# A change to a kernel

A Trainium2 kernel in raw Bass. Each change is traced through the code before it is run; then its result is given, and at the end why.

## The inputs

From the reference program:

~~~python
D_MODEL = 1024
BATCH = 1
SEQ = 128
DEPTH = 1
DEC_BATCH = 1
DEC_SEQ = 128
PAST_LEN = 128
GRID_W = 64
EPS = 1e-6
SSM_WIDTH = D_MODEL // 2
SSM_GROUP = 16
SSM_GROUPS = SSM_WIDTH // SSM_GROUP
SSM_STATE = 64
MLA_HEADS = 8
QK_NOPE = 64
QK_ROPE = 32
V_DIM = 64
Q_RANK = 384
KV_RANK = 256
MLA_WIDTH = MLA_HEADS * V_DIM
MIX_WIDTH = SSM_WIDTH + MLA_WIDTH
IN_WIDTH = SSM_WIDTH + Q_RANK + KV_RANK + QK_ROPE
IN_SPLITS = (SSM_WIDTH, SSM_WIDTH + Q_RANK, SSM_WIDTH + Q_RANK + KV_RANK)
ROPE_BASE = 10000.0
Q_BLOCK = 128
N_KEYS = 128
N_EXPERTS = N_KEYS * N_KEYS
PEER_HEADS = 8
PEER_TOPK = 16
KEY_DIM = 128
TOKEN_BLOCK = 128
kernel_name = "hymba_s5_mla_peer_prefix_dit"
F32 = jnp.float32
~~~

The reference program's inputs, by name, type and shape:

~~~text
x_prompt: float32 [1, 128, 1024]
x_sample: float32 [1, 128, 1024]
c: float32 [1, 1024]
cache_ckv: float32 [1, 1, 128, 256]
cache_krope: float32 [1, 1, 128, 32]
state_ssm: float32 [1, 1, 2, 2, 32, 64]
c_ctx: float32 [1024]
w_mod: float32 [1, 1024, 6144]
b_mod: float32 [1, 6144]
norm1: float32 [1, 1024]
w_in: float32 [1, 1024, 1184]
ssm_lam_re: float32 [1, 2, 32, 64]
ssm_lam_im: float32 [1, 2, 32, 64]
ssm_log_dt: float32 [1, 2, 32]
ssm_b_re: float32 [1, 2, 32, 64, 16]
ssm_b_im: float32 [1, 2, 32, 64, 16]
ssm_c_re: float32 [1, 2, 32, 16, 64]
ssm_c_im: float32 [1, 2, 32, 16, 64]
ssm_d: float32 [1, 512]
w_glu: float32 [1, 512, 512]
q_norm: float32 [1, 384]
w_uq: float32 [1, 384, 768]
kv_norm: float32 [1, 256]
w_uk: float32 [1, 256, 512]
w_uv: float32 [1, 256, 512]
w_out: float32 [1, 1024, 1024]
norm2: float32 [1, 1024]
w_query: float32 [1, 1024, 2048]
sub_keys: float32 [1, 8, 2, 128, 128]
u_table: float32 [1, 16384, 1024]
v_table: float32 [1, 16384, 1024]
final_norm: float32 [1024]
~~~

## The kernel

This version passes the check below. Parts that the changes do not touch are left out, as marked.

~~~python
import math
from contextlib import ExitStack
import numpy as np
import concourse.bass as bass
from concourse import mybir
F32 = mybir.dt.float32
U32 = mybir.dt.uint32
ALU = mybir.AluOpType
ACT = mybir.ActivationFunctionType
AX = mybir.AxisListType
P = 128
G = 2
D = 1024
KD = D // P
# ... lines 15 to 25 left out
QKV = QR + ROPE + KVR
HEADS = 8
QK = NOPE + ROPE
SCALE = QK ** -0.5
PH, TOPK, NKEYS = 8, 16, 128
HI = PH * 2
PICKS = PH * TOPK
BATCH = 4
# ... lines 34 to 39 stand in the diff
MAGIC = 12582912.0
INV_2PI = 1.0 / (2.0 * math.pi)
C1 = 6.28125
# ... lines 43 to 49 stand in the diff
PAGES += [("mod2a.0", 15), ("out1.1", 14), ("out0.0", 2), ("mod2a.1", 8), ("out1.0", 13), ("mod2a.2", 9), ("mod2a.3", 15), ("query0.0", 8), ("query0.1", 9)]
PAGES += [(f"mod2b.{i}", (15, 3)[i % 2]) for i in range(4)]
PAGES += [("query1.0", LATE2), ("query1.1", LATE), ("query2.0", 1), ("query2.1", 14), ("query3.0", 8), ("query3.1", 9)]
# ... lines 53 to 64 stand in the diff
    for pick in range(PICKS * G):
        if pick in arriving:
            queue.insert(0, (arriving[pick], None))
        page_, prior = queue.pop(0)
        rows.append(page_)
        before.append(prior)
        count[page_] = count.get(page_, 0) + 1
        uses.append(count[page_])
        if pick - 2 in ADDED:
            queue.append((rows[pick - 2], pick - 2))
        if pick not in ADDED and (page_ != 15 or pick >= 45):
            queue.append((page_, pick))
    return rows, before, uses
ADDED = [2, 5, 9, 13] + list(range(41, 96, 4))
def summed_rank(pick):
    return pick + 1 - added_rank(pick)
def added_rank(pick):
    return sum(p <= pick for p in ADDED)
# ... lines 83 to 109 left out
def layer(nc, x_prompt, x_sample, consts_in, powers_in, w_mod01, w_mod2, b_mod, w_in_u, w_in_qkv, bmat, cmat,
          w_glu, w_uq, kv_norm, w_ukv, w_out, w_query, keys, uv_table,
          final_norm, cache_ckv, cache_krope,
          y_prompt, y_sample, new_ckv, new_krope, new_ssm):
    plan = bank_plan()
    ROW, ROW_BEFORE, ROW_USE = row_plan()
    with ExitStack() as ctx:
        def sb(name, shape, dt=F32):
            return ctx.enter_context(nc.sbuf_tensor(name, shape, dt))
        def sem(name):
            return ctx.enter_context(nc.semaphore(name))
        WIN0 = 8 * PAGE
        Y0 = WIN0 + 128 + 4096
        Z0 = Y0 + 2 * DT * 6 * SP_
        TAB0 = Z0 + 2 * 4 * 8 * 2 * SL
        U0 = TAB0 + 2 * DT * SL
        MEM = U0 + 1024
        TOK1 = 15 * PAGE
# ... lines 128 to 133 stand in the diff
        mixT = hT
        modrow = sb("modrow", [P, 3, 512])
        brow = sb("brow", [P, 512])
        scol = sb("scol", [P, KD, 32])
        krope = sb("krope", [P, 3, ROPE])
        cqT1 = sb("cqT1", [P, QR])
        ones0 = sb("ones0", [P, 2 * SL])
# ... lines 141 to 147 stand in the diff
            cut[name] = consts[:, at:at + n]
            at += n
        ccol = cut["ccol"].rearrange("p (k g) -> p k g", k=KD)
        lam_sb, dcol, n1col, n2col, qncol, kvcol = (cut[k] for k in ("lam", "dcol", "n1col", "n2col", "qncol", "kvcol"))
        h0_sb = cut["h0"].rearrange("p (r a g) -> p r a g", r=2, g=G)
# ... lines 153 to 157 left out
        def part(n):
            o[0] += n
            return small[:, o[0] - n:o[0]]
        msx, rstd = part(2), part(2)
        ms_a, rstd_a = part(4), part(4)
        ms_2, rstd_2 = part(2), part(2)
        ms_f, rstd_f = part(2), part(2)
        rad4 = part(DT)
        hlast = part(2 * DT)
# ... lines 167 to 178 stand in the diff
            o[0] += n
            return mem[:, o[0] - n:o[0]]
        tops = part(64).rearrange("p (i n) -> p i n", i=4)
        topi = part(64).bitcast(U32).rearrange("p (i n) -> p i n", i=4)
        topf = part(64).rearrange("p (i n) -> p i n", i=4)
        best = part(UP).rearrange("p (a n) -> p a n", a=2)
        pos = part(UP).bitcast(U32).rearrange("p (a n) -> p a n", a=2)
# ... lines 186 to 191 stand in the diff
        o = [6 * PAGE]
        def early(n):
            o[0] += n
            return mem[:, o[0] - n:o[0]]
# ... lines 196 to 223 left out
        rt = mem[:, 11 * PAGE:11 * PAGE + 512].rearrange("p (i a d) -> p i a d", i=2, a=HEADS)
        far = mem[:, 6 * PAGE:8 * PAGE]
# ... lines 226 to 252 left out
        g2b = late[:, 2048:4096].rearrange("p (g n) -> p g n", g=G)
        fnb, out2 = late[:, 4096:5120], late[:, 5120:6144]
        keys_sb = page(10).rearrange("p (i n) -> p i n", i=HI)
        s_sb = [late[:, 4096 + 512 * u:4608 + 512 * u] for u in range(4)] + [yb[:, 1536:2048]]
        s_sb += [late[:, 512 * u:512 * u + 512] for u in range(UNITS - 5)]
# ... lines 258 to 261 left out
        diag = page(12)[:, 0:DEEP * P].rearrange("p (k n) -> p k n", k=DEEP)
        root_diag = [diag[:, DEEP - 1, :], cqT1[:, 0:P]]
        def row_of(pick):
            return page(ROW[pick])
        filled = [sem(f"bank{b}_filled") for b in range(8)]
        emptied = [sem(f"bank{b}_emptied") for b in range(8)]
        landed = {p: sem(f"page{p}_landed") for p in (0, 1, 2, 3, 4, 5, 6, 7, 8, 9, 13, 14, 15, LATE, LATE2)}
        uq_tail_in = sem("uq_tail_in")
        mod_used = sem("mod_used")
        consts_here, powers_in_, x_in, b_in, c_in, brow_in, late_in = (
            sem(n) for n in ("consts_here", "powers_here", "x_in", "b_in", "c_in", "brow_in", "late_in"))
        kvb_in, keys_in, fn_in, cache_in = (sem(n) for n in ("kvb_in", "keys_in", "fn_in", "cache_in"))
        act_step, dve_step, pool_step, pool_set = sem("act_step"), sem("dve_step"), sem("pool_step"), sem("pool_set")
        silu_ready, dt_ready, lrp_ready, mag_ready, arg_ready, sine_ready, coef_used = (
            sem(n) for n in ("silu_ready", "dt_ready", "lrp_ready", "mag_ready", "arg_ready", "sine_ready", "coef_used"))
        angle_ready, tab_ready, xpow_ready, x0_ready, lag0_ready, ypow_ready = (
            sem(n) for n in ("angle_ready", "tab_ready", "xpow_ready", "x0_ready", "lag0_ready", "ypow_ready"))
        sqx_ready, rstdx_ready, xn_ready = sem("sqx_ready"), sem("rstdx_ready"), sem("xn_ready")
        cols_ready = sem("cols_ready")
        sqa_ready, rstda_ready, latent_ready, ckv_ready, krope_ready = (
            sem(n) for n in ("sqa_ready", "rstda_ready", "latent_ready", "ckv_ready", "krope_ready"))
        rad4_ready, dec_ready, bu_ready, bu_used, prod_ready, v_ready, g_ready, qd_ready, qp_ready, last_ready = (
            sem(n) for n in ("rad4_ready", "dec_ready", "bu_ready", "bu_used", "prod_ready", "v_ready", "g_ready",
                             "qd_ready", "qp_ready", "last_ready"))
        sum_ready, out_used, cols2_ready, rootd_ready = (sem(n) for n in ("sum_ready", "out_used", "cols2_ready", "rootd_ready"))
        qkv_used, first_ready = sem("qkv_used"), sem("first_ready")
        ut_in, toep_in = ([sem(f"{n}_in{c}") for c in range(NC)] for n in ("ut", "toep"))
        y_ready, ysb_ready, ysh_ready, y_read, yg_ready, ygh_ready, ssm_ready = (
            sem(n) for n in ("y_ready", "ysb_ready", "ysh_ready", "y_read", "yg_ready", "ygh_ready", "ssm_ready"))
        q_ready, k_ready, nb_ready, exp_ready, rr_ready, probs_ready = (
            sem(n) for n in ("q_ready", "k_ready", "nb_ready", "exp_ready", "rr_ready", "probs_ready"))
        g1_ready, sq2_ready, rstd2_ready, h2_ready, g2_ready = (
            sem(n) for n in ("g1_ready", "sq2_ready", "rstd2_ready", "h2_ready", "g2_ready"))
        scores_ready, best_ready, gexp_ready, idx_ready, gates_ready = (
            sem(n) for n in ("scores_ready", "best_ready", "gexp_ready", "idx_ready", "gates_ready"))
        row_landed = {p: sem(f"row{p}_landed") for p in sorted(set(ROW))}
        dots_ready, gel_ready, wts_ready, diag_ready, row_free, row_added = (
# ... lines 299 to 306 stand in the diff
            return psum[:, plan[name][0], :]
        def wait_filled(eng, name):
            b, n = plan[name]
            eng.wait_ge(filled[b], n)
# ... lines 311 to 327 left out
        SRC |= {f"mod2{s}.{i}": w_mod2["ab".index(s), i] for s in "ab" for i in range(4)}
        SRC |= {f"in_u.{i}": w_in_u[:, PAGE * i:PAGE * i + PAGE] for i in range(2)}
        SRC |= {f"qkv.{i}": w_in_qkv[:, 3 * QKV * i:min(3 * i + 3, KD) * QKV] for i in range(3)}
        SRC |= {"uq": w_uq[:, 0:1920], "ukv": w_ukv, "glu": w_glu}
        SRC |= {f"out{n}.{i}": w_out[n][:, PAGE * i:PAGE * i + PAGE] for n in range(2) for i in range(2)}
        SRC |= {f"query{n}.{i}": w_query[n][:, PAGE * i:PAGE * i + PAGE] for n in range(4) for i in range(2)}
# ... lines 334 to 337 left out
        def _(sp):
            def wait_used(name):
                if name in MOD:
                    sp.wait_ge(mod_used, MOD.index(name) + 1)
                else:
                    wait_filled(sp, LAST_USE[name])
            def load(name):
# ... lines 345 to 349 left out
                sp.dma_start(page(at_)[:, 0:src.shape[1]], src).then_inc(landed[at_], 16)
            def inputs_to_chunks(c):
                wait_emptied(sp, f"u_{c}")
                for j in range(4):
                    sp.dma_start(ut[:, c, j, :], us[32 * j:32 * j + 32, :, c, :]).then_inc(ut_in[c], 16)
            def kernel_windows(c):
                wait_emptied(sp, "K")
                for j in range(4):
                    rows = kern[32 * j:32 * j + 32, c, :]
                    windows = bass.AP(rows.tensor, rows.offset, [list(rows.ap[0]), [SP_, STEP], [1, STEP * SP_]])
                    sp.dma_start(toep[:, c, j, :], windows).then_inc(toep_in[c], 16)
            sp.dma_start(consts[:, :], consts_in).then_inc(consts_here, 16)
            sp.dma_start(powers.rearrange("p a k -> p (a k)"), powers_in).then_inc(powers_in_, 16)
            sp.dma_start(bm.rearrange("p r a q -> p (r a q)"), bmat).then_inc(b_in, 16)
            for k in range(2):
                load(f"mod0.{k}")
            sp.dma_start(x[:, 0, :], x_prompt).then_inc(x_in, 16)
            sp.dma_start(x[:, 1, :], x_sample).then_inc(x_in, 16)
            for k in range(2, 6):
                load(f"mod0.{k}")
            sp.wait_ge(pool_set, 1)
            sp.dma_start(brow[0:12, :], b_mod).then_inc(brow_in, 16)
            load("mod0.6")
            load("mod0.7")
            sp.dma_start(cm.rearrange("p r a q -> p (r a q)"), cmat).then_inc(c_in, 16)
            load("in_u.0")
            load("in_u.1")
            sp.dma_start(krope[:, 1, :], cache_krope).then_inc(late_in, 16)
            wait_filled(sp, "xT_0_1")
            sp.dma_start(kvb, kv_norm.to_broadcast([P, KVR])).then_inc(kvb_in, 16)
# ... lines 380 to 383 left out
            sp.wait_ge(coef_used, 1)
            load("uq")
            sp.dma_start(page(0)[:, 1344:1728], w_uq[:, 1920:2304]).then_inc(uq_tail_in, 16)
# ... lines 387 to 395 left out
            sp.wait_ge(last_ready, 2 * NC)
            load("mod2a.0")
            sp.wait_ge(y_ready, 2)
            load("out1.1")
            load("out0.0")
            sp.wait_ge(y_ready, NC)
            for n in range(ORDER["mod2a.1"], ORDER["mod2b.0"]):
                load(PAGES[n][0])
            sp.dma_start(page(10), keys).then_inc(keys_in, 16)
            wait_filled(sp, "at0")
            sp.dma_start(att[1].ckvn[:, 0, :], cache_ckv).then_inc(cache_in, 16)
# ... lines 407 to 410 left out
            sp.wait_ge(sq2_ready, 1)
            load("query1.1")
            load("mod2b.3")
            for n in range(ORDER["query2.0"], len(PAGES)):
                load(PAGES[n][0])
            sp.wait_ge(best_ready, 8)
# ... lines 417 to 425 stand in the diff
        def _(pe):
            def start(name):
                b, n = plan[name]
                if n > 1:
# ... lines 430 to 461 left out
            def pair_step(s, i):
                name, j0 = f"mq2{s}", 2 * "ab".index(s)
# ... lines 464 to 496 left out
            def input_weights(c):
                if c == 0:
                    pe.wait_ge(xpow_ready, 1)
                for r in range(2):
                    out = start(f"W_{c}_{r}")
                    for a in range(8):
                        for e in range(2):
                            es = slice(64 * e, 64 * e + 64)
# ... lines 505 to 529 left out
            def s5_in(u):
# ... lines 531 to 535 left out
                for r in range(2):
                    for a in range(8):
                        d, j = a // 4, a % 4
                        for e in range(2):
                            es = slice(64 * e, 64 * e + 64)
# ... lines 541 to 544 left out
            def y_local(u):
# ... lines 546 to 549 left out
                for j in range(4):
                    for e in range(2):
                        es = slice(64 * e, 64 * e + 64)
                        pe.matmul(out[es, 64 * j:64 * j + 64], toep[es, u, j, :], ut[es, u, j, :], start=j == 0, stop=False,
                                  tile_position=(64 * e, 64 * e))
            def y_carried(u):
                pe.wait_ge(sum_ready, 2 * u + 2)
                out = psum[:, 4 + u % 2, :]
                for j in range(4):
                    for d in range(2):
                        a = 4 * d + j
                        for r in range(2):
                            for e in range(2):
                                es = slice(64 * e, 64 * e + 64)
# ... lines 564 to 668 left out
            def out_projection(g, half, ks, first=False, last=False):
                name = f"mix_{g}_{half}"
                out = start(name) if first else bank(name)
                for i, k in enumerate(ks):
                    arrived(f"out{half}.{k // 4}")
                    mixed = ygh[:, 1, k, :] if g and k < 4 else mixT[:, k, P * g:P * g + P]
                    mm = pe.matmul(out, mixed, weight(f"out{half}.{k // 4}", 512, 4)[:, k % 4, :],
                                   start=first and i == 0, stop=last and i == len(ks) - 1)
                if last:
# ... lines 678 to 737 left out
                score_parts(f"sc_0_0{'ab'[half]}", 0, range(2 * half, 2 * half + 2))
            def accumulate(pick):
                g, first, last = pick // PICKS, pick % PICKS == 0, pick % PICKS == PICKS - 1
                if first:
# ... lines 742 to 749 stand in the diff
                        finish(mm, f"acc_{g}_{half}")
                if not last:
                    mm.then_inc(row_free, 1)
                elif g == 0:
# ... lines 754 to 832 left out
            out_projection(0, 0, range(4), last=True)
            columns_turned()
            out_projection(0, 1, range(4), last=True)
# ... lines 836 to 854 left out
            for pick in range(PICKS * G):
# ... lines 856 to 883 left out
                elif pick == 41:
                    out_projection(1, 0, range(6, 8), last=True)
                elif pick in (42, 43):
                    out_projection(1, 1, range(2 * pick - 80, 2 * pick - 78), last=pick == 43)
# ... lines 888 to 921 left out
                if pick not in ADDED:
                    accumulate(pick)
        @block.scalar
        def _(act):
# ... lines 926 to 1064 left out
            def first_query(half):
                name, two = f"qry_0_0{'ab'[half]}", slice(2 * half, 2 * half + 2)
                evacuate(qryT[:, two, :], bank(name).rearrange("p (i n) -> p i n", i=4)[:, two, :], name)
            def first_scored(half):
                name, two = f"sc_0_0{'ab'[half]}", slice(256 * half, 256 * half + 256)
                evacuate(s_sb[0][:, two], bank(name)[:, two], name)
                wait_emptied(act, name)
                act.sem_inc(scores_ready, 1)
            def soft_exp(found, lo, n_):
                act.wait_ge(best_ready, found)
# ... lines 1075 to 1082 stand in the diff
                    step(act.activation(inner, s_, ACT.Square, scale=math.sqrt(CUBE)))
                    step(act.activation(inner, inner, ACT.Identity, scale=s_, bias=s_))
                    step(act.activation(inner, inner, ACT.Tanh, scale=ROOT))
                    step(act.activation(half_dot, s_, ACT.Copy, scale=0.5))
                    act.activation(gel[:, cut_], inner, ACT.Identity, scale=half_dot, bias=half_dot).then_inc(gel_ready, 1)
                else:
# ... lines 1089 to 1096 stand in the diff
                act.wait_ge(wts_ready, pick + 1)
                if pick >= DEEP and pick - DEEP not in ADDED:
                    act.wait_ge(row_free, summed_rank(pick - DEEP))
                act.activation(diag[:, slot, :], ident, ACT.Copy, scale=wts[:, cut_]).then_inc(diag_ready, 1)
            act.wait_ge(consts_here, 16)
# ... lines 1102 to 1189 left out
            for pick in range(PICKS * G):
# ... lines 1191 to 1218 left out
                elif pick in BY_TANH:
                    two = 2 * BY_TANH.index(pick)
# ... lines 1221 to 1255 left out
                elif pick == 86:
                    scored(1, 3)
                elif pick in (104, 105, 106, 107):
                    spread_evac("g2", (pick - 104) // 2, pick % 2, g2b[:, (pick - 104) // 2, :], g2_ready)
# ... lines 1260 to 1272 stand in the diff
            def step(ins):
                n[0] += 1
                ins.then_inc(pool_step, 1)
                pool.wait_ge(pool_step, n[0])
# ... lines 1277 to 1282 left out
            step(pool.tensor_tensor(pair_sel.rearrange("p (j g) -> p j g", j=2), ident[:, 0:64].rearrange("p (j c) -> p j c", j=2)[:, :, 0:G],
                                    ident[:, 64:128].rearrange("p (j c) -> p j c", j=2)[:, :, 0:G], ALU.add))
# ... lines 1285 to 1287 left out
            def inverse_root(out, src, width, sem_, count, signal):
                pool.wait_ge(sem_, count)
                for lo, hi, w in width:
                    step(pool.tensor_scalar(src[:, lo:hi], src[:, lo:hi], 1.0 / w, EPS, ALU.mult, ALU.add))
                pool.tensor_tensor(out, src, half_neg[:, 0:src.shape[1]], ALU.pow).then_inc(signal, 1)
            inverse_root(rstd, msx, [(0, 2, D)], sqx_ready, 2, rstdx_ready)
# ... lines 1294 to 1300 left out
            for e in range(2):
                es = slice(64 * e, 64 * e + 64)
# ... lines 1303 to 1310 left out
            def s5_sums(u):
# ... lines 1312 to 1319 left out
                for r, op in ((0, ALU.add), (1, ALU.subtract)):
# ... lines 1321 to 1323 left out
            def s5_turns(u):
# ... lines 1325 to 1327 left out
                for r in range(2):
                    pool.wait_ge(qp_ready, 2 * u + 2)
                    pool.tensor_tensor(view(u, r), view(u, r), view(u, 2 + r), ALU.add).then_inc(sum_ready, 1)
            def s5_last(u):
                pool.wait_ge(sum_ready, 2 * u + 2)
                hl = hlast.rearrange("p (d r c j) -> p d r c j", d=2, r=2, c=NC)
# ... lines 1334 to 1339 stand in the diff
                    else:
                        wait_filled(pool, "at1")
                elif page_ == 3:
                    pool.wait_ge(mod_used, MOD.index("mod2b.3") + 1)
                elif page_ in (4, 5):
                    pool.wait_ge(qkv_used, page_ - 3)
                elif page_ in (2, 13):
                    pool.wait_ge(out_used, 1 + (2, 13).index(page_))
                elif page_ == 0:
                    wait_filled(pool, "q_1_1")
                elif page_ in (6, 7):
                    pool.wait_ge(sq2_ready, 2)
                elif page_ in (1, 14):
# ... lines 1353 to 1355 left out
            def gather(pick):
                if pick == 0:
                    pool.wait_ge(first_ready, 1)
                elif pick == 1 or pick % BATCH == 0:
                    pool.wait_ge(idx_ready, pick // BATCH + 1)
                if ROW_BEFORE[pick] is None:
                    available(ROW[pick], pick)
                elif ROW_BEFORE[pick] in ADDED:
# ... lines 1364 to 1369 stand in the diff
            for u in range(NC):
                if u + 1 < NC:
                    s5_sums(u + 1)
                if u == 1:
# ... lines 1374 to 1380 left out
            inverse_root(rstd_2[:, 0:1], ms_2[:, 0:1], [(0, 1, D)], sq2_ready, 1, rstd2_ready)
            for pick in range(PICKS * G):
                gather(pick)
                if pick == 4:
                    inverse_root(rstd_a[:, 2:4], ms_a[:, 2:4], [(0, 1, QR), (1, 2, KVR)], sqa_ready, 4, rstda_ready)
                if pick == 53:
# ... lines 1387 to 1397 stand in the diff
            step(pool.tensor_scalar(ms_f[:, 1:2], ms_f[:, 1:2], 1.0 / D, ms_low, ALU.mult, ALU.add))
            pool.tensor_tensor(rstd_f[:, 1:2], ms_f[:, 1:2], half_neg[:, 0:1], ALU.pow).then_inc(rstdf_ready, 1)
        @block.vector
        def _(dve):
# ... lines 1402 to 1406 left out
            def tt(out, a, b, op):
                step(dve.tensor_tensor(out, a, b, op))
# ... lines 1409 to 1412 left out
            tt(lr, lre, dtv, ALU.mult)
            dve.wait_ge(powers_in_, 16)
            dve.tensor_tensor(mag, powers, by_power(lr), ALU.mult).then_inc(lrp_ready, 1)
            tt(turns, lim, dtv, ALU.mult)
            step(dve.tensor_scalar(kturn, turns, INV_2PI, MAGIC, ALU.mult, ALU.add))
            step(dve.tensor_scalar(kturn, kturn, MAGIC, None, ALU.subtract))
            step(dve.scalar_tensor_tensor(turns, kturn, -C1, turns, ALU.mult, ALU.add))
            step(dve.scalar_tensor_tensor(turns, kturn, -C2, turns, ALU.mult, ALU.add))
            step(dve.tensor_scalar(turns, turns, INV_2PI, None, ALU.mult))
            def wrap(s, c, ready):
                step(dve.tensor_scalar(c, s, MAGIC, MAGIC, ALU.add, ALU.subtract))
                tt(s, s, c, ALU.subtract)
                dve.scalar_tensor_tensor(c, s, -1.0, s, ALU.mult, ALU.max).then_inc(ready, 1)
            tt(sang, powers, by_power(turns), ALU.mult)
            wrap(sang, cang, arg_ready)
            tt(t0, lre, lre, ALU.mult)
            tt(t1, lim, lim, ALU.mult)
            tt(t0, t0, t1, ALU.add)
# ... lines 1431 to 1433 left out
            tt(cang, cang, mag, ALU.mult)
            tt(sang, sang, mag, ALU.mult)
            step(dve.tensor_scalar(am1, cang[:, :, 8], -1.0, None, ALU.add))
            tt(t0, am1, lre, ALU.mult)
            tt(t1, sang[:, :, 8], lim, ALU.mult)
            tt(t0, t0, t1, ALU.add)
            tt(fre, t0, rden, ALU.mult)
            tt(t0, sang[:, :, 8], lre, ALU.mult)
            tt(t1, am1, lim, ALU.mult)
            tt(t0, t0, t1, ALU.subtract)
            tt(fim, t0, rden, ALU.mult)
# ... lines 1445 to 1447 left out
            tt(cre, ar4, wide(fre), ALU.mult)
            tt(ct, ai4, wide(fim), ALU.mult)
            tt(cre, cre, ct, ALU.subtract)
            tt(cim, ai4, wide(fre), ALU.mult)
            tt(ct, ar4, wide(fim), ALU.mult)
            tt(cim, cim, ct, ALU.add)
# ... lines 1454 to 1462 left out
            for r, op in ((0, ALU.subtract), (1, ALU.add)):
                tt(xrow[:, r], by_row(bm, r), steps_back(cre), ALU.mult)
                tt(sparer, by_row(bm, 1 - r), steps_back(cim), ALU.mult)
# ... lines 1466 to 1471 left out
            tt(tabs[:, 1, :, :], turns.unsqueeze(2).to_broadcast([P, DT, SL]), chunk_no.unsqueeze(1).to_broadcast([P, DT, SL]), ALU.mult)
            s_, c_ = tabs[:, 1, :, :], tabs[:, 0, :, :]
            step(dve.tensor_scalar(c_, s_, MAGIC, MAGIC, ALU.add, ALU.subtract))
            wait_filled(dve, "mcol")
            mc = bank("mcol").rearrange("p (q j c) -> p c q j", q=4, j=4)
            for half in range(2):
                ks = slice(4 * half, 4 * half + 4)
                step(dve.scalar_tensor_tensor(acol[:, :, ks], mc[:, 0:G, :, 2 + half], 1.0,
                                              n1col[:, ks].unsqueeze(1).to_broadcast([P, G, 4]), ALU.add, ALU.mult))
# ... lines 1481 to 1484 left out
            for g in range(G):
                for k in range(4):
                    ins = dve.tensor_scalar(hT[:, k, P * g:P * g + P], bank(f"xT_{g}_0")[:, P * k:P * k + P],
                                            acol[:, g, k:k + 1], bcol[:, g, k:k + 1], ALU.mult, ALU.add)
                    if k == 3:
                        empties(ins, f"xT_{g}_0")
            tt(s_, s_, c_, ALU.subtract)
# ... lines 1492 to 1495 left out
            tt(ya, mat(cm, 0), lag_re, ALU.mult)
            tt(spare, mat(cm, 1), lag_im, ALU.mult)
            dve.tensor_tensor(ya, ya, spare, ALU.subtract).then_inc(ypow_ready, 1)
            dve.wait_ge(ypow_ready, 1)
            tt(yb_, mat(cm, 1), lag_re, ALU.mult)
            tt(spare, mat(cm, 0), lag_im, ALU.mult)
# ... lines 1502 to 1513 left out
            def s5_scans(u):
# ... lines 1515 to 1518 left out
                for r in range(2):
                    dve.wait_ge(v_ready, 2 * u + r + 1)
                    dve.tensor_tensor_scan(work[u][:, 2 * r + 1, :], dec[:, u % 2, :, :].rearrange("p a n -> p (a n)"),
                                           work[u][:, 2 * r, :], 0.0, ALU.mult, ALU.add).then_inc(g_ready, 1)
# ... lines 1523 to 1529 left out
            def skip(c):
                dve.wait_ge(ysh_ready, c + 1)
                for g in range(G):
                    ins = dve.scalar_tensor_tensor(yT[:, c, g, :].rearrange("p (n s) -> p n s", s=STEP),
                                                   us[:, ::-1, c, CHUNKS * g:CHUNKS * g + CHUNKS].rearrange("p s n -> p n s"), dcol[:, c:c + 1],
                                                   psum[:, 4 + c % 2, 256 + P * g:256 + P * g + P].rearrange("p (n s) -> p n s", s=STEP),
                                                   ALU.mult, ALU.add)
                ins.then_inc(y_read, 1)
            def gated(g):
                dve.wait_ge(ygh_ready, 1)
                wait_emptied(dve, f"glu{g}")
                dve.scalar_tensor_tensor(ygh[:, 1, :, :] if g else mixT[:, 0:4, 0:P], th, 1.0, ygh[:, g, :, :],
                                         ALU.add, ALU.mult).then_inc(ssm_ready, 1)
            def softmax_max(g, q):
                a = att[g]
                some = slice(a.per * q, a.per * q + a.per)
# ... lines 1546 to 1556 left out
            def residual(g, half):
                name, cut_ = f"mix_{g}_{half}", slice(512 * half, 512 * half + 512)
                dve.wait_ge(g1_ready, 2 * g + 2)
                wait_filled(dve, name)
                empties(dve.tensor_tensor(tmpB[g][:, cut_], bank(name), g1b[g][:, cut_], ALU.mult), name)
                wait_emptied(dve, name)
                tt(x[:, g, cut_], x[:, g, cut_], tmpB[g][:, cut_], ALU.add)
            def norm_columns():
# ... lines 1565 to 1568 left out
                for half in range(2):
                    ks = slice(4 * half, 4 * half + 4)
                    step(dve.tensor_copy(bcol[:, :, ks], sc[:, 0:G, :, 2 + half]))
                    step(dve.scalar_tensor_tensor(acol[:, :, ks], sc[:, 0:G, :, half], 1.0, bcol[:, :, ks], ALU.add, ALU.add))
                    tt(acol[:, :, ks], acol[:, :, ks], n2col[:, ks].unsqueeze(1).to_broadcast([P, G, 4]), ALU.mult)
# ... lines 1574 to 1577 left out
            def normed_first():
                wait_filled(dve, "h2T_0_0")
                for k in range(4):
                    ins = dve.tensor_scalar(hT[:, k, 0:P], bank("h2T_0_0")[:, P * k:P * k + P], acol[:, 0, k:k + 1], bcol[:, 0, k:k + 1],
                                            ALU.mult, ALU.add)
                    if k == 3:
                        empties(ins, "h2T_0_0")
            def square_sum(g):
                dve.tensor_tensor_reduce(out=tmpB[g], in0=x[:, g, :], in1=x[:, g, :], scale=1.0, scalar=0.0,
                                         op0=ALU.mult, op1=ALU.add, accum_out=ms_2[:, g:g + 1]).then_inc(sq2_ready, 1)
                dve.wait_ge(sq2_ready, g + 1)
            def rotary(dst, src, tmp, heads, tail):
# ... lines 1590 to 1596 left out
                tail(dve.tensor_tensor(dst, tmp[:, 0], tmp[:, 1], ALU.add))
# ... lines 1598 to 1603 left out
            def tables_first(u, heads):
                dve.wait_ge(scores_ready, heads[1] if u == 0 else SCORED.index(u) + 1)
                tables = slice(2 * heads[0], 2 * heads[1])
                keys_ = [s_sb[u][:, NKEYS * r:NKEYS * r + NKEYS] for r in range(2 * heads[0], 2 * heads[1])]
                top8(keys_, s2, tops[:, tables], topi[:, tables], 0)
            def tables_second(heads):
                lo, hi = heads
                n_, tables = hi - lo, slice(2 * lo, 2 * hi)
# ... lines 1612 to 1615 left out
                step(dve.tensor_tensor(cand[:, lo:hi].rearrange("p a (i j) -> p a i j", i=TOPK),
                                       pair[:, :, 0, :].unsqueeze(3).to_broadcast(wide),
                                       pair[:, :, 1, :].unsqueeze(2).to_broadcast(wide), ALU.add))
# ... lines 1619 to 1639 left out
            def top8(rows, spare, out_v, out_i, first_):
                for r, row in enumerate(rows):
                    last = dve.max(out_v[:, r, first_:first_ + 8], row)
                step(last)
                for r, row in enumerate(rows):
                    last = dve.max_index(out_i[:, r, first_:first_ + 8], out_v[:, r, first_:first_ + 8], row)
                    if first_ == 0:
                        last = dve.match_replace(spare[:, r, :], out_v[:, r, 0:8], row, LOW)
                step(last)
            def gates(u):
                return gate[:, UP * u:UP * u + UP].rearrange("p (a n) -> p a n", a=2)
            def number(u, heads=(0, 2), ranks=(0, TOPK)):
# ... lines 1652 to 1660 left out
                for a in range(lo, hi):
# ... lines 1662 to 1665 left out
                    step(dve.tensor_reduce(numbers[:, a, :, 0:m], spot, AX.X, ALU.add))
                ids = idx[:, UP * u:UP * u + UP].rearrange("p (a n) -> p a n", a=2)[:, lo:hi, first_:end]
                step(dve.scalar_tensor_tensor(ids, numbers[:, lo:hi, 0, 0:m], float(NKEYS), numbers[:, lo:hi, 1, 0:m], ALU.mult, ALU.add))
                dve.sem_inc(idx_ready, (hi - lo) * m // BATCH)
            def normalise(u, part_, heads=(0, 2)):
                lo, hi = heads
                g_, n_ = gates(u)[:, lo:hi], hi - lo
                dve.wait_ge(gexp_ready, part_ + 1)
                step(dve.tensor_reduce(ssum[:, 0:n_], g_, AX.X, ALU.add))
# ... lines 1675 to 1685 stand in the diff
            def add_row(pick):
# ... lines 1687 to 1693 stand in the diff
                    dve.wait_ge(row_added, rank - 1)
                    ins = dve.scalar_tensor_tensor(side, row, weight_, side, ALU.mult, ALU.add)
                ins.then_inc(row_added, 1)
            def prompt_experts():
                dve.wait_ge(g2_ready, 2)
                for half in range(2):
                    name, cut_ = f"acc_0_{half}", slice(512 * half, 512 * half + 512)
                    wait_filled(dve, name)
                    dve.wait_ge(row_added, len(ADDED))
                    empties(dve.tensor_tensor(out2[:, cut_], bank(name), side[:, half, :], ALU.add), name)
                    wait_emptied(dve, name)
                    tt(out2[:, cut_], out2[:, cut_], g2b[:, 0, cut_], ALU.mult)
                    tt(x[:, 0, cut_], x[:, 0, cut_], out2[:, cut_], ALU.add)
                dve.tensor_tensor_reduce(out=out2, in0=x[:, 0, :], in1=x[:, 0, :], scale=1.0, scalar=0.0,
                                         op0=ALU.mult, op1=ALU.add, accum_out=ms_f[:, 0:1]).then_inc(sqf_ready, 1)
                dve.wait_ge(sqf_ready, 1)
            def finish_prompt():
                dve.wait_ge(rstdf_ready, 1)
                dve.wait_ge(fn_in, 16)
                dve.scalar_tensor_tensor(h[:, 0, :], x[:, 0, :], rstd_f[:, 0:1], fnb, ALU.mult, ALU.mult).then_inc(y_out_ready, 1)
            def sample_half(half):
                name, cut_ = f"acc_1_{half}", slice(512 * half, 512 * half + 512)
                dve.wait_ge(g2_ready, 4)
                wait_filled(dve, name)
# ... lines 1718 to 1738 stand in the diff
            s5_products(1)
            s5_scans(0)
            s5_turns(0)
            s5_products(2)
# ... lines 1743 to 1765 left out
            dve.scalar_tensor_tensor(first_idx, topi[:, 0, 0:1], float(NKEYS), topi[:, 1, 0:1], ALU.mult, ALU.add).then_inc(first_ready, 1)
# ... lines 1767 to 1772 left out
            for pick in range(PICKS * G):
                product(pick)
                if pick - 2 in ADDED:
# ... lines 1776 to 1787 left out
                elif pick in FIRST_SEARCH:
                    search(1, FIRST_SEARCH.index(pick))
# ... lines 1790 to 1796 left out
                elif pick == 46:
                    residual(1, 1)
                    square_sum(1)
                elif pick == PICKS + 23:
# ... lines 1801 to 1808 stand in the diff
                    at_, left = divmod(pick - first_, every)
                    if left == 0 and 0 <= at_ < 10:
# ... lines 1811 to 1816 stand in the diff
    inv = (1.0 / (np.float32(base) ** (np.arange(0, half, 2, dtype=np.float32) / np.float32(half)))).astype(np.float32)
    row = (np.arange(tokens) // grid).astype(np.float32)[:, None] * inv
    col = (np.arange(tokens) % grid).astype(np.float32)[:, None] * inv
    ang = np.concatenate([row, row, col, col], axis=-1)
    sign = np.where((np.arange(ROPE) // (ROPE // 4)) % 2 == 0, -1.0, 1.0)
    return np.stack([np.cos(ang), np.sin(ang) * sign], axis=1).astype(np.float32)
# ... lines 1823 to 1829 left out
def with_zeros(a):
    return np.ascontiguousarray(np.stack([np.zeros_like(a), a], axis=-1)).reshape(P, -1)
# ... lines 1832 to 1841 left out
    return np.eye(P, dtype=np.float32).reshape(P, 2, STEP, SP_).transpose(0, 2, 1, 3).reshape(P, P)
def modulation_steps(w):
    w = np.asarray(w).reshape(KD, P, 12, 512)
    first = w[:, :, 0:8].reshape(KD, P, 2, 2048).transpose(2, 0, 1, 3)
    last = w[:, :, 8:12].reshape(4, 2, P, 2, 2, 512).transpose(3, 0, 2, 1, 4, 5).reshape(2, 4, P, 2048)
    return first, last
# ... lines 1848 to 1851 left out
def kernel(**inputs):
    import concourse.bacc as bacc
    from concourse.bass_utils import run_bass_kernel_spmd as run
    a = {k: np.asarray(v) for k, v in inputs.items()}
    ldt = np.repeat(a["ssm_log_dt"][0][:, :, None], SN, axis=2)
    w_in = a["w_in"][0]
    w_mod01, w_mod2 = modulation_steps(a["w_mod"][0])
    columns = {
        "ccol": np.stack([a["c_ctx"], a["c"][0]], axis=1).reshape(KD, P, G).transpose(1, 0, 2).reshape(P, KD * G),
        "lam": np.concatenate([by_unit(v) for v in (a["ssm_lam_re"][0], a["ssm_lam_im"][0], ldt)], axis=1),
# ... lines 1862 to 1869 left out
    arrays = {
        "x_prompt": a["x_prompt"][0], "x_sample": a["x_sample"][0],
        "consts_in": np.concatenate([columns[k] for k, _ in CONSTS], axis=1),
        "powers_in": lag_powers(), "w_mod01": w_mod01, "w_mod2": w_mod2, "b_mod": a["b_mod"][0].reshape(12, 512),
        "w_in_u": by_partition(w_in[:, 0:SSM], SSM)[0],
        "w_in_qkv": by_partition(np.concatenate([w_in[:, SSM:SSM + QR], w_in[:, SSM + QR + KVR:], w_in[:, SSM + QR:SSM + QR + KVR]],
                                                axis=1), QKV)[0],
        "bmat": np.concatenate([by_state(a[k][0]) for k in ("ssm_b_re", "ssm_b_im")], axis=1),
        "cmat": np.concatenate([by_state(a[k][0].transpose(0, 1, 3, 2)) for k in ("ssm_c_re", "ssm_c_im")], axis=1),
        "w_glu": by_partition(a["w_glu"][0], SSM)[0],
        "w_uq": by_partition(a["w_uq"][0], 384).transpose(1, 0, 2).reshape(P, 6 * 384), "kv_norm": a["kv_norm"],
        "w_ukv": by_partition(np.concatenate([a["w_uk"][0], a["w_uv"][0]], axis=0), 512)[0],
        "w_out": by_partition(a["w_out"][0], 512),
        "w_query": by_partition(a["w_query"][0], 512),
        "keys": a["sub_keys"][0].reshape(HI, NKEYS, P).transpose(2, 0, 1),
        "uv_table": np.concatenate([a["u_table"][0], a["v_table"][0]], axis=1), "final_norm": a["final_norm"][None],
        "cache_ckv": a["cache_ckv"][0, 0], "cache_krope": a["cache_krope"][0, 0],
# ... lines 1887 to 1893 stand in the diff
    r = run(nc, [arrays], core_ids=[0]).results[0]
    return (r["y_prompt"].reshape(1, P, D), r["y_sample"].reshape(1, P, D), r["new_ckv"].reshape(1, 1, P, KVR),
            r["new_krope"].reshape(1, 1, P, ROPE), r["new_ssm"].reshape(1, 1, 2, 2, SG, SN))
~~~

## The check

Each version is built for the chip and then run in the instruction-level simulator with its race detector on. The run must end, and the outputs must be finite and agree with the reference within bounds. A version can fail by a data race, a semaphore race, a deadlock, NaN or inf, wrong values, a read of memory that it has not written, or a refusal by the build. The simulator fills memory that was never written with NaN and refuses most reads of bytes that still belong to an earlier tile. The race detector takes semaphore waits and drains, with what follows from them, as order. Queue order serves between TensorE's matmuls and transposes, except in the row-tile case below; on another engine it does not order a compute instruction's write after an earlier compute instruction's read, whatever the distance. It also counts as data races, when nothing orders them, two engines on one PSUM bank and 32-partition quadrant, reads included; two matmuls from different row tiles of one tiling mode into one bank and quadrant; and two Pool instructions in which different Q7 cores both read or both write the same 16 partitions, the cores being counted from each operand's start partition. A wait on an engine's compute instruction covers its earlier compute instructions. Most reads of SBUF or PSUM bytes last written under another tensor's name are refused, padding included.

## Change 1, to the kernel above

~~~diff
--- before.py
+++ after.py
@@ -34,6 +34,7 @@
 NB = PICKS // BATCH
 NU = G * NB
 DEEP = 12
+SLOTS = 16
 UNITS = 8
 UP = PICKS * G // UNITS
 PAGE = 2048
@@ -43,7 +44,8 @@
 C2 = 2.0 * math.pi - C1
 LOW = -3.0e38
 TWO_PI = 6.283185
-LATE, LATE2 = 16, 17
+LATE, LATE2, SPARE = 16, 17, 18
+RING = 4096
 PAGES = [(f"mod0.{k}", (0, 1, 2, 3, 4, 5, 0, 1)[k]) for k in range(8)]
 PAGES += [("in_u.0", 2), ("in_u.1", 3), ("qkv.0", 4), ("qkv.1", 5), ("qkv.2", 0), ("mod1.0", 1), ("uq", 6), ("ukv", 7)]
 PAGES += [(f"mod1.{k}", 1 + k % 3) for k in range(1, 8)] + [("glu", 3), ("out0.1", 1)]
@@ -53,12 +55,12 @@
 ORDER = {name: n for n, (name, _) in enumerate(PAGES)}
 SCORED = [0, 0, 1, 2, 4, 5, 3, 6, 7]
 BY_TANH = [28, 29, 30, 31]
-DIRECT = [PICKS * G - 2, PICKS * G - 1]
+LAST = PICKS * G - 1
 CUBE, ROOT = 0.044715, math.sqrt(2.0 / math.pi)
 FIRST_SEARCH = [15, 16, 17, 18, 20, 21, 22, 24, 25, 27]
 SEARCH = {2: (54, 1), 3: (77, 2)} | {u: (32 * u - 30, 2) for u in range(4, 8)}
 def row_plan():
-    free = [15, 3, 4, 5, 2, 13]
+    free = [SPARE, 15, 3, 4, 5, 2, 13]
     arriving = {11: 0, 45: 15, 54: 6, 55: 7, 86: 1, 87: 14, 92: 8}
     rows, before, uses, queue = [], [], [], [(p, None) for p in free]
     count = {}
@@ -128,6 +130,7 @@
         mem = sb("mem", [P, MEM])
         late = sb("late", [P, 6176])
         yb = sb("yb", [P, 2048])
+        spare_page = sb("spare_page", [P, PAGE])
         x = sb("x", [P, G, D])
         h = sb("h", [P, G, D])
         hT = sb("hT", [P, KD, G * P])
@@ -141,7 +144,7 @@
         half_neg = sb("half_neg", [P, 4])
         half_pi = sb("half_pi", [P, 1])
         consts = sb("consts", [P, sum(n for _, n in CONSTS)])
-        small = sb("small", [P, 807])
+        small = sb("small", [P, 821])
         psum = ctx.enter_context(nc.psum_tensor("psum", [P, 8, 512], F32))
         cut, at = {}, 0
         for name, n in CONSTS:
@@ -167,12 +170,13 @@
         pair_sel = part(4)
         acol, bcol = part(G * KD).rearrange("p (g k) -> p g k", g=G), part(G * KD).rearrange("p (g k) -> p g k", g=G)
         mx, nb, rs, rr = part(8), part(8), part(8), part(8)
-        dots, gel, wts = part(DEEP), part(DEEP), part(DEEP)
+        dots, gel, wts = part(SLOTS), part(SLOTS), part(SLOTS)
         krt = part(2 * ROPE).rearrange("p (i a d) -> p i a d", i=2, a=1)
         ssum, rsum = part(2), part(2)
         idx = part(PICKS * G).bitcast(U32)
         gate = part(PICKS * G)
         first_idx = part(1).bitcast(U32)
+        last_idx = part(2).bitcast(U32)
         inner, half_dot = part(1), part(1)
         o = [12 * PAGE + DEEP * P]
         def part(n):
@@ -186,6 +190,8 @@
         halves = part(2 * UP).bitcast(U32).rearrange("p (a r n) -> p a r n", a=2, r=2)
         halvesf, numbers = (part(2 * UP).rearrange("p (a r n) -> p a r n", a=2, r=2) for _ in range(2))
         def page(n):
+            if n == SPARE:
+                return spare_page[:, :]
             if n >= LATE:
                 return late[:, PAGE * (n - LATE):PAGE * (n - LATE) + PAGE]
             return mem[:, PAGE * n:PAGE * n + PAGE]
@@ -299,8 +305,8 @@
             sem(n) for n in ("dots_ready", "gel_ready", "wts_ready", "diag_ready", "row_free", "row_added"))
         sqf_ready, rstdf_ready, y_out_ready, stored = sem("sqf_ready"), sem("rstdf_ready"), sem("y_out_ready"), sem("stored")
         ckv_stored, ssm_stored = sem("ckv_stored"), sem("ssm_stored")
-        rows_scaled, low_summed, low_squared, low_normed = sem("rows_scaled"), sem("low_summed"), sem("low_squared"), sem("low_normed")
-        low_out = sem("low_out")
+        low_summed, low_squared, low_normed, low_out = sem("low_summed"), sem("low_squared"), sem("low_normed"), sem("low_out")
+        last_u_landed, last_idx_ready = sem("last_u_landed"), sem("last_idx_ready")
         ms_low = msx[:, 0:1]
         block = ctx.enter_context(nc.Block())
         def bank(name):
@@ -417,9 +423,10 @@
             sp.dma_start(fnb, final_norm.to_broadcast([P, D])).then_inc(fn_in, 16)
             sp.wait_ge(y_out_ready, 1)
             sp.dma_start(y_prompt, h[:, 0, :]).then_inc(stored, 16)
+            sp.wait_ge(low_out, 1)
             sp.wait_ge(y_out_ready, 2)
-            sp.dma_start(y_sample[:, 512:D], h[:, 1, 512:D]).then_inc(stored, 16)
-            sp.wait_ge(stored, 3 * 16)
+            sp.dma_start(y_sample, h[:, 1, :]).then_inc(stored, 16)
+            sp.wait_ge(stored, 2 * 16)
             sp.wait_ge(ckv_stored, 2 * 16)
             sp.wait_ge(ssm_stored, 16)
         @block.tensor
@@ -742,8 +749,10 @@
                     for half in range(2):
                         start(f"acc_{g}_{half}")
                 pe.wait_ge(diag_ready, summed_rank(pick))
-                for half in range(1 if pick in DIRECT else 0, 2):
-                    ends = pick == DIRECT[0] - 1 if g == 1 and half == 0 else last
+                if pick == LAST:
+                    pe.wait_ge(row_landed[ROW[pick]], 16 * ROW_USE[pick])
+                for half in range(1 if pick == LAST else 0, 2):
+                    ends = pick == LAST - 1 if g == 1 and half == 0 else last
                     mm = pe.matmul(bank(f"acc_{g}_{half}"), diag[:, pick % DEEP, :],
                                    row_of(pick)[:, D + 512 * half:D + 512 * half + 512], start=first, stop=ends)
                     if ends:
@@ -1075,8 +1084,8 @@
                 cut_ = gate[:, lo:lo + n_]
                 act.activation(cut_, cut_, ACT.Exp).then_inc(gexp_ready, 1)
             def weigh(pick):
-                slot = pick % DEEP
-                cut_ = slice(slot, slot + 1)
+                slot, scalar = pick % DEEP, pick % SLOTS
+                cut_ = slice(scalar, scalar + 1)
                 act.wait_ge(dots_ready, pick + 1)
                 if pick in BY_TANH:
                     s_ = dots[:, cut_]
@@ -1089,8 +1098,8 @@
                     act.activation(gel[:, cut_], dots[:, cut_], ACT.Gelu_apprx_tanh).then_inc(gel_ready, 1)
                 act.wait_ge(gates_ready, pick // BATCH + 1)
                 act.wait_ge(gel_ready, pick + 1)
-                if pick - DEEP in ADDED:
-                    act.wait_ge(row_added, added_rank(pick - DEEP))
+                if pick - SLOTS in ADDED:
+                    act.wait_ge(row_added, added_rank(pick - SLOTS))
                 act.activation(wts[:, cut_], gel[:, cut_], ACT.Copy, scale=gate[:, pick:pick + 1]).then_inc(wts_ready, 1)
                 if pick in ADDED:
                     return
@@ -1260,13 +1269,11 @@
                 for u, (first_, every) in SEARCH.items():
                     if pick == first_ + 9 * every:
                         soft_exp(2 * u + 2, UP * u, UP)
-            act.wait_ge(low_summed, len(DIRECT))
+            act.wait_ge(low_summed, 1)
             act.activation(h[:, 1, 0:512], x[:, 1, 0:512], ACT.Square, accum_out=ms_low).then_inc(low_squared, 1)
             act.wait_ge(low_normed, 1)
             act.wait_ge(rstdf_ready, 2)
             act.activation(h[:, 1, 0:512], out2[:, 0:512], ACT.Copy, scale=rstd_f[:, 1:2]).then_inc(low_out, 1)
-            act.wait_ge(low_out, 1)
-            act.dma_start(y_sample[:, 0:512], h[:, 1, 0:512]).then_inc(stored, 16)
         @block.gpsimd
         def _(pool):
             n = [0]
@@ -1334,6 +1341,8 @@
                 for r in range(2):
                     pool.tensor_copy(hl[:, :, r, u, :], view(u, r)[:, :, 0, CHUNKS].rearrange("p (d j) -> p d j", d=2)).then_inc(last_ready, 1)
             def available(page_, pick):
+                if page_ == SPARE:
+                    return
                 if page_ == 15:
                     if pick < 45:
                         pool.wait_ge(mod_used, MOD.index("mod2b.2") + 1)
@@ -1364,6 +1373,14 @@
                     pool.wait_ge(row_added, added_rank(ROW_BEFORE[pick]))
                 else:
                     pool.wait_ge(row_free, summed_rank(ROW_BEFORE[pick]))
+                if pick == LAST:
+                    halves_of_rows = uv_table.rearrange("n (s d) -> (n s) d", s=2)
+                    pool.wait_ge(last_idx_ready, 2)
+                    pool.indirect_dma_start(row_of(pick)[:, 0:D], None, halves_of_rows,
+                                            bass.IndirectOffsetOnAxis(ap=last_idx[:, 0:1], axis=0)).then_inc(last_u_landed, 16)
+                    pool.indirect_dma_start(row_of(pick)[:, D:2 * D], None, halves_of_rows,
+                                            bass.IndirectOffsetOnAxis(ap=last_idx[:, 1:2], axis=0)).then_inc(row_landed[ROW[pick]], 16)
+                    return
                 pool.indirect_dma_start(row_of(pick), None, uv_table,
                                         bass.IndirectOffsetOnAxis(ap=idx[:, pick:pick + 1] if pick else first_idx, axis=0)).then_inc(row_landed[ROW[pick]], 16)
             s5_sums(0)
@@ -1387,11 +1404,6 @@
                     inverse_root(rstd_2[:, 1:2], ms_2[:, 1:2], [(0, 1, D)], sq2_ready, 2, rstd2_ready)
                 if pick == 4 * (NB + 8):
                     inverse_root(rstd_f[:, 0:1], ms_f[:, 0:1], [(0, 1, D)], sqf_ready, 1, rstdf_ready)
-            for pick in DIRECT:
-                low = row_of(pick)[:, D:D + 512]
-                pool.wait_ge(g2_ready, 4)
-                pool.wait_ge(row_landed[ROW[pick]], 16 * ROW_USE[pick])
-                pool.tensor_tensor(low, low, g2b[:, 1, 0:512], ALU.mult).then_inc(rows_scaled, 1)
             pool.wait_ge(low_squared, 1)
             step(pool.tensor_scalar(ms_low, ms_low, 1.0 / D, EPS, ALU.mult, ALU.add))
             pool.wait_ge(sqf_ready, 2)
@@ -1675,11 +1687,18 @@
                 step(dve.reciprocal(rsum[:, 0:n_], ssum[:, 0:n_]))
                 step(dve.tensor_tensor(g_, g_, rsum[:, 0:n_].unsqueeze(2).to_broadcast([P, n_, TOPK]), ALU.mult))
                 dve.sem_inc(gates_ready, n_ * BATCH)
+            def last_row_halves():
+                dve.wait_ge(idx_ready, NU)
+                for i in range(2):
+                    dve.tensor_scalar(last_idx[:, i:i + 1], idx[:, LAST:LAST + 1], 2.0, float(i), ALU.mult, ALU.add).then_inc(last_idx_ready, 1)
             def product(pick):
-                slot, row = pick % DEEP, row_of(pick)
+                slot, row = pick % SLOTS, row_of(pick)
                 if pick % PICKS == 0:
                     dve.wait_ge(h2_ready, pick // PICKS + 1)
-                dve.wait_ge(row_landed[ROW[pick]], 16 * ROW_USE[pick])
+                if pick == LAST:
+                    dve.wait_ge(last_u_landed, 16)
+                else:
+                    dve.wait_ge(row_landed[ROW[pick]], 16 * ROW_USE[pick])
                 dve.tensor_tensor_reduce(out=row[:, 0:D], in0=row[:, 0:D], in1=h[:, pick // PICKS, :],
                                          scale=1.0, scalar=0.0, op0=ALU.mult, op1=ALU.add,
                                          accum_out=dots[:, slot:slot + 1]).then_inc(dots_ready, 1)
@@ -1687,7 +1706,7 @@
                 rank = added_rank(pick)
                 dve.wait_ge(wts_ready, pick + 1)
                 row = row_of(pick)[:, D:2 * D].rearrange("p (a n) -> p a n", a=2)
-                weight_ = wts[:, pick % DEEP:pick % DEEP + 1]
+                weight_ = wts[:, pick % SLOTS:pick % SLOTS + 1]
                 if rank == 1:
                     ins = dve.tensor_scalar(side, row, weight_, None, ALU.mult)
                 else:
@@ -1718,21 +1737,22 @@
                 empties(dve.tensor_tensor(out2[:, cut_], bank(name), g2b[:, 1, cut_], ALU.mult), name)
                 wait_emptied(dve, name)
                 tt(x[:, 1, cut_], x[:, 1, cut_], out2[:, cut_], ALU.add)
-            def add_low(pick):
-                n = DIRECT.index(pick) + 1
-                dve.wait_ge(rows_scaled, n)
-                dve.wait_ge(wts_ready, pick + 1)
-                dve.scalar_tensor_tensor(x[:, 1, 0:512], row_of(pick)[:, D:D + 512], wts[:, pick % DEEP:pick % DEEP + 1], x[:, 1, 0:512],
+            def finish_sample():
+                low = row_of(LAST)[:, D:D + 512]
+                dve.wait_ge(g2_ready, 4)
+                dve.wait_ge(row_landed[ROW[LAST]], 16 * ROW_USE[LAST])
+                tt(low, low, g2b[:, 1, 0:512], ALU.mult)
+                sample_half(0)
+                dve.wait_ge(wts_ready, LAST + 1)
+                dve.scalar_tensor_tensor(x[:, 1, 0:512], low, wts[:, LAST % SLOTS:LAST % SLOTS + 1], x[:, 1, 0:512],
                                          ALU.mult, ALU.add).then_inc(low_summed, 1)
-                dve.wait_ge(low_summed, n)
-            def finish_sample():
-                for pick in DIRECT:
-                    add_low(pick)
-                dve.tensor_tensor(out2[:, 0:512], x[:, 1, 0:512], fnb[:, 0:512], ALU.mult).then_inc(low_normed, 1)
                 sample_half(1)
                 high = x[:, 1, 512:D]
                 dve.tensor_tensor_reduce(out=out2[:, 512:D], in0=high, in1=high, scale=1.0, scalar=0.0,
                                          op0=ALU.mult, op1=ALU.add, accum_out=ms_f[:, 1:2]).then_inc(sqf_ready, 1)
+                dve.wait_ge(low_summed, 1)
+                dve.wait_ge(fn_in, 16)
+                dve.tensor_tensor(out2[:, 0:512], x[:, 1, 0:512], fnb[:, 0:512], ALU.mult).then_inc(low_normed, 1)
                 dve.wait_ge(rstdf_ready, 2)
                 dve.scalar_tensor_tensor(h[:, 1, 512:D], high, rstd_f[:, 1:2], fnb[:, 512:D], ALU.mult, ALU.mult).then_inc(y_out_ready, 1)
             s5_products(0)
@@ -1801,8 +1821,6 @@
                     prompt_experts()
                 elif pick == PICKS + 51:
                     finish_prompt()
-                elif pick == DIRECT[0]:
-                    sample_half(0)
                 if pick in (26, 27, 28, 29):
                     softmax_max(1, pick - 26)
                 for u, (first_, every) in SEARCH.items():
@@ -1811,6 +1829,8 @@
                         search(u, at_)
                     elif pick == first_ + 9 * every + 2:
                         normalise(u, u + 1)
+                        if u == UNITS - 1:
+                            last_row_halves()
             finish_sample()
 def rope_tables(tokens=P, grid=64, base=10000.0):
     half = ROPE // 2
@@ -1887,7 +1907,7 @@
     }
     arrays = {k: np.ascontiguousarray(v) for k, v in arrays.items()}
     outs = {"y_prompt": (P, D), "y_sample": (P, D), "new_ckv": (P, KVR), "new_krope": (P, ROPE), "new_ssm": (2 * 2 * TILES, P)}
-    nc = bacc.Bacc("TRN2", target_bir_lowering=False, num_devices=1)
+    nc = bacc.Bacc("TRN2", target_bir_lowering=False, num_devices=1, dynamic_dma_scratch_size=RING)
     aps = {k: nc.dram_tensor(k, v.shape, F32, kind="ExternalInput").ap() for k, v in arrays.items()}
     aps |= {k: nc.dram_tensor(k, s, F32, kind="ExternalOutput").ap() for k, s in outs.items()}
     layer(nc, **aps)
~~~

### Trace

1. Hunks in order.
 - Constants: `SLOTS = 16`, page number `SPARE = 18`, `RING = 4096`, `LAST = 255` replacing `DIRECT`; `free` gains SPARE in front.
 - Memory: `spare_page` [P, 2048]; `small` 807 to 821; `dots/gel/wts` 16 wide; `last_idx` 2 wide; `page(18)`.
 - Semaphores: `rows_scaled` out, `last_u_landed` and `last_idx_ready` in.
 - SP: one `y_sample` store after `low_out` and `y_out_ready` 2; `stored` target 32.
 - PE: pick 255 waits for its landing and does half 1 only; `acc_1_0` ends at 254.
 - ACT: scalars by `% 16`, `low_summed` 1, no store.
 - Pool: SPARE free at once, LAST gathered in two halves, the scaling loop removed.
 - DVE: `last_row_halves`, `product`, `add_row`, a new `finish_sample`.
 - Builder: scratch size 4096.

2. Space. `small` grows by 3·4 + 2 = 14, and 807 + 14 = 821, exact. SBUF grows by 8192 + 56 = 8248 bytes per partition. The scratch reservation is 16 KiB by default and becomes 4096, which returns 12288. Net use falls by 4040 bytes.

3. Does the smaller ring hold the gathers? At 16 bytes a descriptor, 4096 bytes per partition is 256 descriptors. A 128-row transfer puts about 9 per side on an engine, so 13 gathers in flight need about 117. The Trainium skill does not say how the builder checks this size, so a small doubt stays.

4. Row plan, first trips. Picks 0..6 take 18, 15, 3, 4, 5, 2, 13. Pick 2 is ADDED, so its page is queued at pick 4. Pick 7 pops (18, 0), 8 pops (4, 3), 9 pops (3, 2), 10 pops (5, 4), and 11 takes page 0. Every prior is older than its gather. Pick 9 waits for `row_added` of pick 2, done in DVE's iteration 4. No cycle. `row_landed` is built from `set(ROW)`, so key 18 exists. Page 18 has its own tensor and the gather writes all 2048 columns before any read.

5. Page 15 moves from pick 0 to pick 1. `available(15, 1)` still waits for `mod2b.2`, so the gather itself is safe. It then leaves the queue until 45, since `TOK1 = 15 * PAGE` places sample attention data there. Do those writers wait for the row of pick 1, rather than pick 0? Those lines are left out. A write fed by a PE bank filled after `accumulate(1)` is ordered by that fill. This cannot be decided from the print. Pages 2, 13, 4, 5 and 3 each shift one pick later, which only relaxes their waits.

6. Reuse distance. Arrivals bring the pool to 13 pages from pick 92. An ADDED row p is queued at p+2 behind 11 others and popped at p+14; its neighbour p+1 is popped at p+13. The largest distance is 14, and 13 after the ADDED picks end.
 Can `product(pick)` overwrite `dots` while ACT still reads it? With 12 slots, distance 13 would allow that. With 16, DVE's landing wait follows Pool's wait for a row at or after pick-14. That row's `row_free` follows `diag_ready`, which covers ACT's read for pick-16. If the row is ADDED, `row_added` follows `wts_ready` for it, which again covers earlier ACT work. At arrivals 86 and 87 there is no prior, but gather 85 waited for about pick 75, later than 71.

7. ACT's side. `gel` and `wts` of pick-16 are read by ACT itself, and the same chain orders those reads before the new `dots_ready` wait ends. DVE readers of `wts` are covered by `if pick - SLOTS in ADDED` with `row_added`. The 12-deep `diag` keeps its `row_free` wait at pick-12; if that pick is ADDED, the slot's last reader was pick-24, passed by earlier waits.

8. `last_row_halves`. Unit 7 has (194, 2). Searches run to 212; at 214 `divmod` gives at_ = 10, so the `elif` runs. `idx_ready` must reach NU = 64 on this same engine: units number 8 each, the printed `normalise` contains none, and the searches of all units end by 212. The body of `search` is left out, but no later search call exists. Would a shortfall hang? Picks from 224 on need those counts in any case, and nothing after 214 would supply them.
 Values: 16383·2 + 1 = 32767, exact in fp32 and converted to uint32. Both columns increment `last_idx_ready`; Pool waits for 2.

9. Split gather. `(n s) d` makes half-row 2i the u part and 2i+1 the v part, matching `concatenate([u, v], axis=1)`. They land in [0, D) and [D, 2D). The v part alone raises `row_landed`, keeping `16 * ROW_USE` exact; the u part has its own semaphore, so no mixed increments meet one wait. `product(255)` writes only [0, D), disjoint from the v DMA. The gather waits for the prior row's `row_free` before both DMAs.

10. PE end. At 254 both halves run; half 0 carries `finish`, half 1 carries `row_free`. At 255 only half 1 runs, after `diag_ready` and the v landing, and finishes `acc_1_1`. It reads columns D+512 on, while DVE scales D to D+512. Disjoint.

11. `finish_sample`. DVE waits `g2_ready` 4 and the landing, scales `low` with a step, then `sample_half(0)` forms `x` low with steps. After `wts_ready` 256 it adds slot 15's weight times `low`. The direct row is thus counted once, with g2 applied once.
 ACT's Square overwrites `h[:, 1, 0:512]`, last read by `product(255)`; `low_summed` is a later DVE increment and covers it. Next, `out2[:, 0:512]` is rewritten by DVE after `low_summed` and `fn_in`, and its prior read was stepped.

12. Outputs. Pool adds the low mean square after `low_squared`, and the high one after `sqf_ready` 2. ACT's last write waits for `rstdf_ready` 2, which follows its Square through Pool. SP waits for `low_out` 1 and `y_out_ready` 2, covering both halves of `h`. Two stores give 32. The removed Pool loop's waits on `g2_ready` and the landing now stand in DVE.

13. Semaphores: net two more (row 18, two new, one removed); the printed names total about 150, below the 256 on the core, of which some are reserved.

14. Weighing. The riskiest new access is the `dots` overwrite at distance 14, closed by the 16 slots and the row-reuse chain. The split gather is closed by separate semaphores. No printed line yields a fault. The remaining risks are the unprinted writers of page 15, where a data race would be the form, and the ring size. The forecast is a pass.

Verdict before the run: it passes the check (chance of passing: 77 in 100).

### Result

The version passed the check. It also gave the right result on a Trainium2 chip.

## Why change 1 passed

A near version failed with a data race:

~~~text
RaceCondition: Single-core race (core 0)
READ(mem) without proper synchronization with prior op WRITE(mem) that updates row15_landed to 304, but this READ only waited on row15_landed >= 288. The prior op is SDMA packets on SWDGE queue 0 (qPoolDynamic) engines 0,1,2,3,4,5,6,7,8,9,10,11,12,13,14,15 (#256 on engine 0).
Prior Instruction I-6478 :  PL DMACopy out=[dt.float32@mem_set+31744:[[34112, 128], [1, 1024]]] in=[dt.float32@uv_table_set:[[1024, 32768], [1, 1024]], dt.uint32@small_set+814:[[821, 128], [1, 1]], R[Pool_last_index_6476]] queue=qPoolDynamic mode=Copy oob_is_err=True cce_op=AluOpType.bypass single_packet=False ant_dge_precooked=False  update:S[row15_landed]+=16
[cut]
~~~

From that version to this one:

~~~diff
--- before.py
+++ after.py
@@ -750,4 +750,6 @@
                         start(f"acc_{g}_{half}")
                 pe.wait_ge(diag_ready, summed_rank(pick))
+                if pick == LAST:
+                    pe.wait_ge(row_landed[ROW[pick]], 16 * ROW_USE[pick])
                 for half in range(1 if pick == LAST else 0, 2):
                     ends = pick == LAST - 1 if g == 1 and half == 0 else last
~~~

The easiest place to break was the PE read of the last row's v half. For every other pick, `product` waits on `row_landed`. PE inherits the landing through `dots_ready`, `wts_ready` and `diag_ready`, and needs no wait of its own.

The change splits the last gather: `product(LAST)` now waits only on `last_u_landed`, so `diag_ready` proves only that the u half landed. The v half now needs a wait of its own, and here one stands in each reader. DVE has one in `finish_sample`. PE has `pe.wait_ge(row_landed[ROW[pick]], 16 * ROW_USE[pick])`, which is exactly what the near version lacks.

Its message fits. The write starts at 31744 = 15·2048 + 1024, the v half of page 15. The gather I-6478 raises `row15_landed` to 304 = 16·19, and the read had waited only for 288 = 16·18, the previous use. The printed part of the message does not name the reader. It is the PE matmul of pick 255: `product(LAST)` reads only the u half, `finish_sample` waits for the full count before it reads the v half, and the wait that removes the fault is PE's.

The deciding rule comes from the message and the Trainium skill's DMA page: data has landed only at the DMA's full completion count, and an earlier DMA's completion does not show a later one's, even on the same queue. The u half's semaphore therefore says nothing of the v half.

The trace in hindsight. The forecast was right. Step 10 decided it, naming the landing wait on PE before half 1; step 9 supports it by separating the two semaphores, and step 11 places DVE's own wait. Step 7 has one false detail. It says that where pick-12 is ADDED the last reader of the `diag` slot was pick-24. For picks 97, 101 and 105, pick-24 is ADDED too and never used `diag`, so the last readers were picks 37, 29 and 33; for picks 14, 17 and 21 the slot had no earlier reader. The conclusion stands, since those older reads are passed by earlier waits as well. Step 5 left page 15's unprinted writers open; the pass shows no race there in the simulator. Step 3's doubt about the 4096 ring is settled by the build, the run and the right result on the chip. Step 13's total of about 150 semaphores was an estimate. Step 14 named the `dots` overwrite as riskiest, while the near run shows that the v landing on PE was also critical.

To carry over. When one DMA is split in two and an intermediate engine now waits for only one part, check every reader of the other part, on every engine, for a wait on that part's full completion count, its own or one inherited from an engine that made it.
